# Opening phase before the share loop: preparation of the first projections and of the relative-position bias table

A Trainium2 kernel in Tile, reviewed for correctness before it was run.

## The reference

~~~python
import math
import jax, jax.numpy as jnp
from jax import lax
import numpy as np
D_MODEL = 1024
BATCH = 1
SEQ = 512
DEPTH = 1
HEAD_DIM = 64
DIFF_HEADS = 4
DIFF_V_DIM = 2 * HEAD_DIM
DSA_HEADS = 4
DSA_LATENT = 128
DSA_V_DIM = 64
IDX_HEADS = 8
IDX_DIM = 32
DSA_TOPK_MAX = 256
MOBA_HEADS = 4
MOBA_BLOCK = 256
MOBA_TOPK_MAX = 3
N_BUCKETS = 32
MAX_DISTANCE = 128
N_BIAS_HEADS = DIFF_HEADS + DSA_HEADS + MOBA_HEADS
D_FF = 4 * D_MODEL
Q_BLOCK = 128
MOBA_Q_CHUNK = 32
EPS = 1e-6
A_Q = DIFF_HEADS * 2 * HEAD_DIM
A_K = DIFF_HEADS * 2 * HEAD_DIM
A_V = DIFF_HEADS * DIFF_V_DIM
B_Q = DSA_HEADS * DSA_LATENT
B_KV = DSA_LATENT
B_IQ = IDX_HEADS * IDX_DIM
B_IK = IDX_DIM
B_IW = IDX_HEADS
C_QKV = MOBA_HEADS * HEAD_DIM
G_COLS = 3 * D_MODEL
SPLIT_SIZES = (A_Q, A_K, A_V, B_Q, B_KV, B_IQ, B_IK, B_IW, C_QKV, C_QKV, C_QKV, G_COLS)
IN_COLS = A_Q + A_K + A_V + B_Q + B_KV + B_IQ + B_IK + B_IW + 3 * C_QKV + G_COLS
kernel_name = 'hybrid_gated_diff_dsa_moba_block'
def rmsnorm(x, g):
    xf = x.astype(jnp.float32)
    y = xf * lax.rsqrt(jnp.mean(xf * xf, axis=-1, keepdims=True) + EPS)
    return y.astype(x.dtype) * g
def split_cols(p):
    out = []
    off = 0
    for n in SPLIT_SIZES:
        out.append(p[..., off:off + n])
        off += n
    return out
def t5_bucket(dist):
    max_exact = N_BUCKETS // 2
    n = jnp.maximum(dist, 0)
    nf = jnp.maximum(n, 1).astype(jnp.float32)
    large = max_exact + (jnp.log(nf / max_exact) / math.log(MAX_DISTANCE / max_exact)
                         * (N_BUCKETS - max_exact)).astype(jnp.int32)
    large = jnp.minimum(large, N_BUCKETS - 1)
    return jnp.where(n < max_exact, n, large)
def diff_attention(q, k, v, lam, lam_init, subln_g, bias_a):
    B, S, H = q.shape[0], q.shape[1], q.shape[2]
    E = v.shape[-1]
    kpos = jnp.arange(S)
    scale = HEAD_DIM ** -0.5
    bias_t = bias_a.T
    def block(i):
        q0 = i * Q_BLOCK
        qb = lax.dynamic_slice_in_dim(q, q0, Q_BLOCK, axis=1)
        qpos = q0 + jnp.arange(Q_BLOCK)
        dist = qpos[:, None] - kpos[None, :]
        bias = bias_t[:, t5_bucket(dist)]
        logits = jnp.einsum('bqhmd,bkhmd->bhmqk', qb, k).astype(jnp.float32) * scale + bias[None, :, None]
        logits = jnp.where(dist >= 0, logits, -jnp.inf)
        p = jax.nn.softmax(logits, axis=-1)
        attn = p[:, :, 0] - lam * p[:, :, 1]
        return jnp.einsum('bhqk,bkhe->bqhe', attn.astype(v.dtype), v)
    o = lax.map(block, jnp.arange(S // Q_BLOCK))
    o = jnp.moveaxis(o, 0, 1).reshape(B, S, H, E)
    o = rmsnorm(o, subln_g) * (1.0 - lam_init)
    return o.reshape(B, S, H * E)
def dsa_attention(q_lat, kv_lat, iq, ik, iw, w_uv, bias_b):
    B, S, H, R = q_lat.shape
    topk = min(DSA_TOPK_MAX, S // 4)
    kpos = jnp.arange(S)
    bidx = jnp.arange(B)[:, None, None]
    hidx = jnp.arange(H)[None, None, :, None]
    bias_t = bias_b.T
    idx_scale = (IDX_HEADS ** -0.5) * (IDX_DIM ** -0.5)
    def block(i):
        q0 = i * Q_BLOCK
        qpos = q0 + jnp.arange(Q_BLOCK)
        qb = lax.dynamic_slice_in_dim(q_lat, q0, Q_BLOCK, axis=1)
        iqb = lax.dynamic_slice_in_dim(iq, q0, Q_BLOCK, axis=1)
        iwb = lax.dynamic_slice_in_dim(iw, q0, Q_BLOCK, axis=1)
        causal = qpos[:, None] >= kpos[None, :]
        s_idx = jax.nn.relu(jnp.einsum('bqhd,bkd->bqhk', iqb, ik))
        score = jnp.einsum('bqhk,bqh->bqk', s_idx, iwb).astype(jnp.float32) * idx_scale
        score = jnp.where(causal[None], score, -jnp.inf)
        _, sel = lax.top_k(score, topk)
        dist = qpos[None, :, None] - sel
        valid = dist >= 0
        kv_sel = kv_lat[bidx, sel]
        logits = jnp.einsum('bqhr,bqkr->bqhk', qb, kv_sel).astype(jnp.float32) * (R ** -0.5)
        bias = bias_t[hidx, t5_bucket(dist)[:, :, None, :]]
        logits = jnp.where(valid[:, :, None, :], logits + bias, -jnp.inf)
        p = jax.nn.softmax(logits, axis=-1)
        return jnp.einsum('bqhk,bqkr->bqhr', p.astype(kv_sel.dtype), kv_sel)
    o = lax.map(block, jnp.arange(S // Q_BLOCK))
    o = jnp.moveaxis(o, 0, 1).reshape(B, S, H, R)
    o = jnp.einsum('bshr,hre->bshe', o, w_uv)
    return o.reshape(B, S, H * DSA_V_DIM)
def moba_attention(q, k, v, bias_c):
    B, S, H, Dh = q.shape
    nb = -(-S // MOBA_BLOCK)
    sp = nb * MOBA_BLOCK
    pad = ((0, 0), (0, sp - S), (0, 0), (0, 0))
    k_bh = jnp.pad(k, pad).reshape(B, nb, MOBA_BLOCK, H, Dh).transpose(0, 3, 1, 2, 4)
    v_bh = jnp.pad(v, pad).reshape(B, nb, MOBA_BLOCK, H, Dh).transpose(0, 3, 1, 2, 4)
    k_mean = jnp.mean(k_bh, axis=3)
    topb = min(MOBA_TOPK_MAX, nb)
    bias_t = bias_c.T
    bi = jnp.arange(B)[:, None, None, None]
    hi = jnp.arange(H)[None, :, None, None]
    hi5 = jnp.arange(H)[None, :, None, None, None]
    blk_ids = jnp.arange(nb)
    in_blk = jnp.arange(MOBA_BLOCK)
    scale = Dh ** -0.5
    def chunk(i):
        q0 = i * MOBA_Q_CHUNK
        qpos = q0 + jnp.arange(MOBA_Q_CHUNK)
        j = q0 // MOBA_BLOCK
        qc = lax.dynamic_slice_in_dim(q, q0, MOBA_Q_CHUNK, axis=1).transpose(0, 2, 1, 3)
        gate = jnp.einsum('bhqd,bhnd->bhqn', qc, k_mean).astype(jnp.float32)
        gate = jnp.where(blk_ids < j, gate, -jnp.inf)
        _, sel = lax.top_k(gate, topb)
        sel_valid = sel < j
        k_sel = k_bh[bi, hi, sel]
        v_sel = v_bh[bi, hi, sel]
        lp = jnp.einsum('bhqd,bhqnkd->bhqnk', qc, k_sel).astype(jnp.float32) * scale
        dist_p = qpos[None, None, :, None, None] - (sel[..., None] * MOBA_BLOCK + in_blk)
        lp = lp + bias_t[hi5, t5_bucket(dist_p)]
        lp = jnp.where(sel_valid[..., None], lp, -jnp.inf).reshape(B, H, MOBA_Q_CHUNK, topb * MOBA_BLOCK)
        k_own = lax.dynamic_slice_in_dim(k_bh, j, 1, axis=2)[:, :, 0]
        v_own = lax.dynamic_slice_in_dim(v_bh, j, 1, axis=2)[:, :, 0]
        lo = jnp.einsum('bhqd,bhkd->bhqk', qc, k_own).astype(jnp.float32) * scale
        dist_o = qpos[:, None] - (j * MOBA_BLOCK + in_blk)[None, :]
        lo = jnp.where(dist_o >= 0, lo + bias_t[:, t5_bucket(dist_o)][None], -jnp.inf)
        p = jax.nn.softmax(jnp.concatenate([lp, lo], axis=-1), axis=-1)
        pp = p[..., :topb * MOBA_BLOCK].reshape(B, H, MOBA_Q_CHUNK, topb, MOBA_BLOCK)
        po = p[..., topb * MOBA_BLOCK:]
        o = (jnp.einsum('bhqnk,bhqnkd->bhqd', pp.astype(v.dtype), v_sel)
             + jnp.einsum('bhqk,bhkd->bhqd', po.astype(v.dtype), v_own))
        return o.transpose(0, 2, 1, 3)
    o = lax.map(chunk, jnp.arange(S // MOBA_Q_CHUNK))
    return jnp.moveaxis(o, 0, 1).reshape(B, S, H * Dh)
def setup_inputs(seed: int = 0) -> dict:
    key = jax.random.key(seed)
    ks = jax.random.split(key, 20)
    def nrm(k, shape, s):
        return jax.random.normal(k, shape, jnp.float32) * s
    return {
        'x': nrm(ks[0], (BATCH, SEQ, D_MODEL), 1.0),
        'c': nrm(ks[1], (BATCH, D_MODEL), 1.0),
        'rel_bias': nrm(ks[2], (N_BUCKETS, N_BIAS_HEADS), 0.5),
        'ada_w': nrm(ks[3], (DEPTH, D_MODEL, 6 * D_MODEL), D_MODEL ** -0.5),
        'ada_b': nrm(ks[4], (DEPTH, 6 * D_MODEL), 0.02),
        'norm_mix': 1.0 + nrm(ks[5], (DEPTH, D_MODEL), 0.02),
        'w_in': nrm(ks[6], (DEPTH, D_MODEL, IN_COLS), D_MODEL ** -0.5),
        'gate_b': nrm(ks[7], (DEPTH, G_COLS), 0.02),
        'diff_lambda': nrm(ks[8], (DEPTH, 4, HEAD_DIM), 0.1),
        'diff_subln': 1.0 + nrm(ks[9], (DEPTH, DIFF_V_DIM), 0.02),
        'dsa_kv_norm': 1.0 + nrm(ks[10], (DEPTH, DSA_LATENT), 0.02),
        'dsa_w_uv': nrm(ks[11], (DEPTH, DSA_HEADS, DSA_LATENT, DSA_V_DIM), DSA_LATENT ** -0.5),
        'w_br_a': nrm(ks[12], (DEPTH, A_V, D_MODEL), A_V ** -0.5),
        'w_br_b': nrm(ks[13], (DEPTH, DSA_HEADS * DSA_V_DIM, D_MODEL), (DSA_HEADS * DSA_V_DIM) ** -0.5),
        'w_br_c': nrm(ks[14], (DEPTH, C_QKV, D_MODEL), C_QKV ** -0.5),
        'w_o': nrm(ks[15], (DEPTH, D_MODEL, D_MODEL), D_MODEL ** -0.5),
        'norm_mlp': 1.0 + nrm(ks[16], (DEPTH, D_MODEL), 0.02),
        'w_ff1': nrm(ks[17], (DEPTH, D_MODEL, D_FF), D_MODEL ** -0.5),
        'w_ff2': nrm(ks[18], (DEPTH, D_FF, D_MODEL), D_FF ** -0.5),
        'norm_final': 1.0 + nrm(ks[19], (D_MODEL,), 0.02),
    }
def reference(x, c, rel_bias, ada_w, ada_b, norm_mix, w_in, gate_b, diff_lambda, diff_subln,
              dsa_kv_norm, dsa_w_uv, w_br_a, w_br_b, w_br_c, w_o, norm_mlp, w_ff1, w_ff2,
              norm_final):
    B, S, _ = x.shape
    bias_tab = rel_bias.astype(jnp.float32)
    bias_a = bias_tab[:, :DIFF_HEADS]
    bias_b = bias_tab[:, DIFF_HEADS:DIFF_HEADS + DSA_HEADS]
    bias_c = bias_tab[:, DIFF_HEADS + DSA_HEADS:]
    cond = jax.nn.silu(c)
    for l in range(DEPTH):
        mod = (cond @ ada_w[l] + ada_b[l]).reshape(B, 6, D_MODEL)[:, :, None, :]
        shift1, scale1, gate1 = mod[:, 0], mod[:, 1], mod[:, 2]
        shift2, scale2, gate2 = mod[:, 3], mod[:, 4], mod[:, 5]
        u = rmsnorm(x, norm_mix[l]) * (1.0 + scale1) + shift1
        aq, ak, av, bq, bkv, biq, bik, biw, cq, ck, cv, g = split_cols(u @ w_in[l])
        lam_init = 0.8 - 0.6 * math.exp(-0.3 * l)
        dl = diff_lambda[l].astype(jnp.float32)
        lam = jnp.exp(jnp.sum(dl[0] * dl[1])) - jnp.exp(jnp.sum(dl[2] * dl[3])) + lam_init
        y_a = diff_attention(aq.reshape(B, S, DIFF_HEADS, 2, HEAD_DIM),
                             ak.reshape(B, S, DIFF_HEADS, 2, HEAD_DIM),
                             av.reshape(B, S, DIFF_HEADS, DIFF_V_DIM),
                             lam, lam_init, diff_subln[l], bias_a) @ w_br_a[l]
        y_b = dsa_attention(bq.reshape(B, S, DSA_HEADS, DSA_LATENT),
                            rmsnorm(bkv, dsa_kv_norm[l]),
                            biq.reshape(B, S, IDX_HEADS, IDX_DIM), bik, biw,
                            dsa_w_uv[l], bias_b) @ w_br_b[l]
        y_c = moba_attention(cq.reshape(B, S, MOBA_HEADS, HEAD_DIM),
                             ck.reshape(B, S, MOBA_HEADS, HEAD_DIM),
                             cv.reshape(B, S, MOBA_HEADS, HEAD_DIM), bias_c) @ w_br_c[l]
        gates = jax.nn.sigmoid(g + gate_b[l]).reshape(B, S, 3, D_MODEL)
        merged = gates[:, :, 0] * y_a + gates[:, :, 1] * y_b + gates[:, :, 2] * y_c
        x = x + gate1 * (merged @ w_o[l])
        u2 = rmsnorm(x, norm_mlp[l]) * (1.0 + scale2) + shift2
        h = jnp.square(jax.nn.relu(u2 @ w_ff1[l]))
        x = x + gate2 * (h @ w_ff2[l])
    return rmsnorm(x, norm_final)
_drawn_inputs = setup_inputs
def setup_inputs(seed=0):
    import zlib
    import numpy as np
    out = dict(_drawn_inputs(seed))
    spreads = {}
    factors = {'norm_mix': 5.567,
     'gate_b': 8.0,
     'diff_lambda': 2.851,
     'diff_subln': 34.745,
     'dsa_kv_norm': 8.0,
     'norm_mlp': 11.762,
     'norm_final': 23.559}
    for name, (base, spread) in spreads.items():
        noise = np.random.default_rng([zlib.crc32(name.encode()), seed]).standard_normal(out[name].shape)
        drawn = base * np.exp(spread * noise) if base else spread * noise
        out[name] = __import__('jax').numpy.asarray(drawn.astype(out[name].dtype))
    for name, factor in factors.items():
        out[name] = (out[name] * factor).astype(out[name].dtype)
    return out
~~~

## The kernel before

This version passed the check below.

Parts that the change does not touch are left out, as marked.

~~~python
import math
from collections import deque
from contextlib import ExitStack
from itertools import chain, islice
import numpy as np
import concourse.bass as bass
import concourse.tile as tile
from concourse import mybir
from concourse.masks import make_identity
from concourse._compat import with_exitstack
F32 = mybir.dt.float32
F32R = mybir.dt.float32r
AF = mybir.ActivationFunctionType
ALU = mybir.AluOpType
AX = mybir.AxisListType
PSUM = bass.MemoryType.PSUM
S = 512
D = 1024
NT = 4
KT = 8
NEG = -1.0e30
TAKEN = -3.0e38
EPS = 1e-6
N_BUCKETS = 32
MAX_DISTANCE = 128
# ... lines 26 to 101 left out
def block_kernel(ctx: ExitStack, tc: tile.TileContext, x, c, rel_bias, ada_w, ada_b, norm_mix, w_in,
# ... lines 103 to 109 left out
    const = ctx.enter_context(tc.tile_pool(name="const", bufs=1))
    small = ctx.enter_context(tc.tile_pool(name="small", bufs=8))
    wp = ctx.enter_context(tc.tile_pool(name="wp", bufs=2))
    big = ctx.enter_context(tc.tile_pool(name="big", bufs=4))
    ps = ctx.enter_context(tc.tile_pool(name="ps", bufs=1, space=PSUM))
    dram = ctx.enter_context(tc.tile_pool(name="dram", bufs=1, space=bass.MemoryType.DRAM))
    ctx.enter_context(tc.manual_schedule())
    flow = Flow()
    NEVER = 1 << 30
    banks = {"mm": 2, "S": 3, "T": 1, "O": 2}
    def bank(tag, name):
        return ps.tile([128, 512], F32, tag=tag, name=name, bufs=banks[tag])
    def big_tile(name, dt=F32, shape=(128, 8, 512)):
        return big.tile(list(shape), dt, tag="big", name=name)
    def s1(name, w=1):
        return small.tile([128, w], F32, tag=f"s{w}", name=name)
# ... lines 126 to 157 left out
    NG = 8
    PRODUCTS = (1, 5, 7, 6, 2, 3, 4)
# ... lines 160 to 170 left out
    def fetch(i, pieces=1):
# ... lines 172 to 174 left out
        raw = wp.tile([128, a, b], F32, tag="raw", name=f"raw_{order[i]}")
# ... lines 176 to 179 left out
    def split_hi(i, p, pieces=2, pool=None):
# ... lines 181 to 184 left out
        if p == 0 and pool:
            both = pool.tile([128, 5120], F32R, tag="acc", name=f"hl_{n}")
            parts[n] = tuple(both[:, j * a * b:(j + 1) * a * b].rearrange("p (a b) -> p a b", a=a) for j in range(2))
        elif p == 0:
            parts[n] = (wp.tile([128, a, b], F32R, tag="hi", name=f"hi_{n}"),
                        wp.tile([128, a, b], F32R, tag="lo", name=f"lo_{n}"))
# ... lines 191 to 206 left out
        fetch(i + 2)
        if i + 1 < len(order) and order[i + 1] not in parts:
            flow.at(when[0], lambda: split_hi(i + 1, 0))
            flow.at(when[1], lambda: split_hi(i + 1, 1))
            flow.at(when[2], lambda: split_lo(i + 1, 0))
            flow.at(when[3], lambda: split_lo(i + 1, 1))
        return parts[name]
    crow = const.tile([8, 128], F32, name="crow")
    nc.sync.dma_start(crow, c.rearrange("o (r p) -> (o r) p", p=128))
    ident = const.tile([128, 128], F32, name="ident")
    make_identity(nc, ident)
    eps = const.tile([128, 1], F32, name="eps")
    nc.vector.memset(eps, EPS)
    ones = const.tile([128, 1], F32, name="ones")
    nc.vector.memset(ones, 1.0)
    dl = const.tile([128, 2, 2, 64], F32, name="dl")
    rb = const.tile([33, 12], F32, name="rb")
    nc.vector.memset(rb, 0.0)
    nc.vector.memset(rb[32:33, :], 1.0)
    nc.gpsimd.dma_start(rb[0:32, :], rel_bias)
    C_NM, C_AB, C_GB, C_SUB, C_KVN, C_ALL = 0, 8, 56, 80, 81, 82
    vrow = const.tile([C_ALL, 128], F32, name="vrow")
    small_rows = [(C_NM, norm_mix, 8), (C_AB, ada_b, 48), (C_GB, gate_b, 24), (C_SUB, diff_subln, 1),
                  (C_KVN, dsa_kv_norm, 1)]
    start = ExitStack()
    st = start.enter_context(tc.tile_pool(name="st", bufs=1))
    oh = st.tile([33, 640], F32, name="oh")
    nc.gpsimd.dma_start(oh, onehot)
    xt = big_tile("xt", shape=(128, 4, 1024))
    for t in range(NT):
        nc.sync.dma_start(xt[:, t], x[t * 128:(t + 1) * 128])
    for r0, src, n in small_rows:
        nc.gpsimd.dma_start(vrow[r0:r0 + n], src.rearrange("o (r p) -> (o r) p", p=128))
    QS = order[:3]
    SHARES = ((0, 2), (2, 4), (4, 6), (6, 8))
    ada = {}
    for n in QS:
        pool, tag = (st, "") if n == "b1" else (wp, "raw")
        raws[n] = pool.tile([128, 8, 256], F32, tag=tag or "raw1", name=f"raw_{n}")
    def fetch_share(q):
        k0, k1 = SHARES[q]
        n, c0 = (k1 - k0) * 128, k0 * 128
        ada[q] = st.tile([128, 8, 2, 256], F32, tag="ada", name=f"ada{q}", bufs=2)[:, :, :, 0:n]
        if n == 128:
            for g in range(2):
                for sl in range(2):
                    nc.sync.dma_start(ada[q][:, 4 * g:4 * g + 4, sl, :], rows(ada_w, g * 512, 4, sl * 1024 + c0, n))
        else:
            for k in range(KT):
                nc.sync.dma_start(ada[q][:, k], ada_w[k * 128:(k + 1) * 128, 0:2048].rearrange(
                    "p (s c) -> p s c", s=2)[:, :, c0:c0 + n])
        for name in QS:
            nc.sync.dma_start(raws[name][:, k0:k1], chunks[name][0][:, k0:k1])
    for q in range(2):
        fetch_share(q)
    vcol = const.tile([128, C_ALL], F32, name="vcol")
    cond = const.tile([128, 8], F32, name="cond")
    le = const.tile([128, 2], F32, name="le")
    nlam = const.tile([128, 1], F32, name="nlam")
    lam_init = 0.8 - 0.6 * math.exp(-0.0)
    xnT = big_tile("xnT")
    junk = st.tile([128, 1024], F32, name="junk")
    xss = [s1(f"ss{t}") for t in range(NT)]
    xtp = {}
    def x_square(t):
        nc.scalar.activation(junk, xt[:, t], AF.Square, accum_out=xss[t])
    def x_norm(t):
        nc.scalar.activation(xss[t], xss[t], AF.Sqrt, bias=eps, scale=1.0 / D)
        nc.vector.reciprocal(xss[t], xss[t])
        nc.vector.tensor_scalar(xt[:, t], xt[:, t], xss[t], None, op0=ALU.mult)
    def x_turn(t):
        for g in range(2):
            tp = xtp[t, g] = bank(("S", "O")[g], f"xtp{t}{g}")
            for k in range(4):
                nc.tensor.transpose(tp[:, k * 128:(k + 1) * 128],
                                    xt[:, t, (4 * g + k) * 128:(4 * g + k + 1) * 128], ident)
    def x_copy(t):
        for g in range(2):
            dst = xnT[:, 4 * g:4 * g + 4, t * 128:(t + 1) * 128]
            srcv = xtp[t, g].rearrange("p (k q) -> p k q", k=4)
            if g == 0:
                nc.vector.tensor_copy(dst, srcv)
            else:
                nc.scalar.activation(dst, srcv, AF.Copy)
    ab = const.tile([128, 2, 8], F32, name="ab")
    vmod = vcol[:, C_AB:C_AB + 16].rearrange("p (s k) -> p s k", s=2)
    uh = big_tile("uh", F32R)
    ul = big_tile("ul", F32R)
    gsum = {}
    def mod_sums(q, ks):
        n = 128 * (SHARES[q][1] - SHARES[q][0])
        m = 2 if q else 4
        if 0 in ks:
            gsum[q] = [st.tile([128, 2, 256], F32, tag=f"gsum{i}", name=f"gsum{q}{i}", bufs=2)[:, :, 0:n]
                       for i in range(m)]
        for k in ks:
            acc, src = gsum[q][k % m], ada[q][:, k]
            if k < m:
                nc.scalar.activation(acc, src, AF.Copy, scale=cond[:, k:k + 1])
            else:
                nc.vector.scalar_tensor_tensor(acc, src, cond[:, k:k + 1], acc, op0=ALU.mult, op1=ALU.add)
        if KT - 1 in ks and q:
            nc.vector.tensor_tensor(gsum[q][0], gsum[q][0], gsum[q][1], op=ALU.add)
    def mod_columns(q):
        k0, k1 = SHARES[q]
        nk = k1 - k0
        gps = bank("S", f"gps{q}")
        tiles = gsum[q][:1] if q else gsum[q]
        for i, g in enumerate(tiles):
            if not q:
                warm(5)
            for s in range(2):
                for k in range(nk):
                    nc.tensor.matmul(gps[:, s * nk + k:s * nk + k + 1], g[:, s, k * 128:(k + 1) * 128], ones,
                                     start=i == s == k == 0, stop=i == len(tiles) - 1, skip_group_check=True)
        ks = slice(k0, k1)
        nc.vector.tensor_tensor(ab[:, :, ks], gps[:, 0:2 * nk].rearrange("p (s k) -> p s k", s=2), vmod[:, :, ks],
                                op=ALU.add)
        nc.vector.scalar_tensor_tensor(ab[:, 1, ks], ab[:, 1, ks], 1.0, vcol[:, C_NM + k0:C_NM + k1],
                                       op0=ALU.add, op1=ALU.mult)
    def make_u(dst, k):
        nc.scalar.activation(dst, xnT[:, k], AF.Identity, bias=ab[:, 0, k:k + 1], scale=ab[:, 1, k:k + 1])
    def make_uh(q):
        for k in range(*SHARES[q]):
            make_u(uh[:, k], k)
    def make_ul(q):
        uts = {k: st.tile([128, 512], F32, tag="ut", name=f"ut{k}", bufs=2) for k in range(*SHARES[q])}
        for k, ut in uts.items():
            make_u(ut, k)
        for k, ut in uts.items():
            nc.vector.tensor_tensor(ul[:, k], ut, uh[:, k].bitcast(F32), op=ALU.subtract)
    def split_share(q, names):
        ks = slice(*SHARES[q])
        for n in names:
            if n not in parts and n == "b1":
                both = st.tile([128, 2, 8, 256], F32R, name="hl_b1")
                parts[n] = (both[:, 0], both[:, 1])
            elif n not in parts:
                parts[n] = tuple(wp.tile([128, 8, 256], F32R, tag=t, name=f"{t}_{n}") for t in ("hi", "lo"))
            hi, lo = parts[n]
            nc.scalar.activation(hi[:, ks], raws[n][:, ks], AF.Copy)
            nc.vector.tensor_tensor(lo[:, ks], raws[n][:, ks], hi[:, ks].bitcast(F32), op=ALU.subtract)
    cps = bank("T", "cps")
    nc.tensor.transpose(cps[:, 0:8], crow, ident[0:8, 0:8])
    nc.scalar.activation(cond, cps[:, 0:8], AF.Exp, scale=-1.0)
    nc.scalar.activation(le[:, 0:1], eps, AF.Sqrt)
    nc.vector.tensor_scalar(cond, cond, 1.0, None, op0=ALU.add)
    nc.vector.reciprocal(cond, cond)
    nc.vector.tensor_tensor(cond, cond, cps[:, 0:8], op=ALU.mult)
    for t in range(NT + 2):
        if t < NT:
            x_square(t)
            x_norm(t)
        if t > 1:
            x_copy(t - 2)
        if t == NT - 1:
            mod_sums(0, range(4))
        if t == NT:
            vps = bank("T", "vps")
            nc.tensor.transpose(vps[:, 0:C_ALL], vrow, ident[0:C_ALL, 0:C_ALL])
            nc.scalar.activation(vcol, vps[:, 0:C_ALL], AF.Copy)
        if 0 < t <= NT:
            x_turn(t - 1)
    mod_sums(0, range(4, KT))
    tab = dram.tile([12, 640], F32, name="tab")
    tabw = [dram.tile([4, 128, 640], F32, name=f"tabw{g}") for g in range(3)]
    ts = st.tile([12, 640], F32, name="ts")
    def bias_table():
        for a, b, tag in ((0, 512, "S"), (512, 640, "T")):
            tps = bank(tag, f"tps{a}")
            nc.tensor.matmul(tps[0:12, 0:b - a], rb, oh[:, a:b], start=True, stop=True)
            nc.scalar.activation(ts[:, a:b], tps[0:12, 0:b - a], AF.Copy)
        nc.gpsimd.dma_start(tab, ts)
    first = {n: bank(tag, f"p_{n}") for n, tag in (("kv", "mm"), ("iq0", "mm"), ("iq1", "S"), ("ik", "S"),
                                                   ("bq00", "O"), ("bq01", "O"))}
    def b_part(n, q, ps=(0, 1, 2)):
        wh, wl = parts[QS[n]]
        names = (("kv", 0), ("iq0", 1)), (("iq1", 0), ("ik", 1)), (("bq00", 0), ("bq01", 1))
        for p in ps:
            w, u = ((wh, uh), (wl, uh), (wh, ul))[p]
            products = [(name, j, k) for name, j in names[n] for k in range(*SHARES[q])]
            if n == 0:
                products.sort(key=lambda e: e[2])
            for name, j, k in products:
                nc.tensor.matmul(first[name], w[:, k, j * 128:(j + 1) * 128], u[:, k],
                                 start=k == 0 and p == 0, stop=k == KT - 1 and p == 2)
                yield
    warm_ps = bank("T", "warm")
    def warm(n):
        for _ in range(n):
            nc.tensor.matmul(warm_ps[:, 0:128], ident, ident, start=True, stop=True)
    LAST = len(SHARES) - 1
    mod_columns(0)
    warm(5)
    split_share(0, QS[:1])
    mod_sums(1, (0, 1))
    make_uh(0)
    mod_sums(1, (2, 3))
    split_share(0, QS[1:])
    make_ul(0)
    bias_table()
    def first_two(q):
        return chain(b_part(0, q, (0, 1)), b_part(1, q, (0, 1)), b_part(0, q, (2,)), b_part(1, q, (2,)))
    for q in range(LAST):
        if q + 2 <= LAST:
            fetch_share(q + 2)
        mod_sums(q + 1, range(4, KT))
        rest = b_part(2, q)
        for _ in chain(first_two(q), islice(rest, 4)):
            pass
        split_share(q + 1, QS[:1])
        if q + 2 <= LAST:
            mod_sums(q + 2, (0, 1))
        mod_columns(q + 1)
        make_uh(q + 1)
        if q + 2 <= LAST:
            mod_sums(q + 2, (2, 3))
        split_share(q + 1, QS[1:])
        make_ul(q + 1)
        if q + 1 == LAST:
            fetch(3)
            fetch(4)
        for _ in rest:
            pass
    def spread_bias(g):
        nc.sync.dma_start(tabw[g], bass.AP(tensor=tab.tensor, offset=tab.offset + 4 * g * 640,
                                           ap=[[640, 4], [0, 128], [1, 640]]))
    for _ in first_two(LAST):
        pass
    start.close()
    att = ExitStack()
    at = att.enter_context(tc.tile_pool(name="at", bufs=1))
    def kv_tile(name, dt=F32):
        return at.tile([128, 512], dt, tag="kv", name=name, bufs=14)
    def p_tile(name, dt=F32):
        return at.tile([128, 512], dt, tag="P", name=name, bufs=5)
    def o_tile(name):
        return at.tile([128, 512], F32R, tag="o", name=name, bufs=8)
    def load_bias(h, pool=None, bufs=2):
        tt = (pool or at).tile([128, 512], F32, tag="T", name=f"T{h}", bufs=bufs)
        nc.sync.dma_start(tt, bass.AP(tensor=tabw[h // 4].tensor, offset=tabw[h // 4].offset + (h % 4) * 128 * 640 + 127,
                                      ap=[[639, 128], [1, 512]]))
        return tt
    def proj(name, chunk, j, evac, tag="mm"):
        dst = bank(tag, name)
        wh, wl = parts[chunk]
        cs = slice(j * 128, (j + 1) * 128)
        for k in range(KT):
            nc.tensor.matmul(dst, wh[:, k, cs], uh[:, k], start=k == 0, stop=False)
            yield
            nc.tensor.matmul(dst, wh[:, k, cs], ul[:, k], start=False, stop=False)
            yield
            nc.tensor.matmul(dst, wl[:, k, cs], uh[:, k], start=False, stop=k == KT - 1)
            if k == KT - 1:
                flow.at(2, lambda: evac(dst))
            yield
    def proj_chunk(chunk, evacs, when=(2, 5, 7, 12)):
        use(chunk, when)
        for j in range(2):
            yield from proj(f"p_{chunk}{j}", chunk, j, evacs[j])
    iqx = big_tile("iqx", F32R, (128, 4, 512))
    iqs = big_tile("iqs", F32R, (96, 8, 384))
    kst = at.tile([96, 512], F32R, tag="kst", name="kst")
    kl = p_tile("kl", F32R)
    iwr = p_tile("iwr")
    iw = const.tile([128, 32], F32, name="iw")
    def put_iq(g, p):
        nc.scalar.activation(iqx[:, 2 * g], p, AF.Copy)
        nc.vector.tensor_tensor(iqx[:, 2 * g + 1], p, iqx[:, 2 * g].bitcast(F32), op=ALU.subtract)
        for r in range(4):
            for b, part in enumerate((0, 1, 0)):
                (nc.gpsimd if r < 2 else nc.sync).dma_start(iqs[32 * b:32 * b + 32, 4 * g + r].bitcast(F32),
                                  iqx[32 * r:32 * r + 32, 2 * g + part, 128:512].bitcast(F32))
    put_iq(0, first["iq0"])
    chunk_bq1 = order.index("bq1")
    for pc in range(2):
        split_hi(chunk_bq1, pc)
        split_lo(chunk_bq1, pc)
    kvT = kv_tile("kvT")
    nc.scalar.activation(kvT, first["kv"], AF.Copy)
    p_ik = first["ik"]
    nc.scalar.activation(kst[0:32], p_ik[0:32], AF.Copy)
    nc.vector.tensor_tensor(kl[0:32], p_ik[0:32], kst[0:32].bitcast(F32), op=ALU.subtract)
    nc.scalar.activation(iwr[32:40], p_ik[32:40], AF.Copy, scale=0.0625)
    nc.sync.dma_start(kst[32:64].bitcast(F32), kst[0:32].bitcast(F32))
    nc.sync.dma_start(kst[64:96].bitcast(F32), kl[0:32].bitcast(F32))
    put_iq(1, first["iq1"])
    for _ in b_part(2, LAST):
        pass
    bq = [None] * 4
    def put_bq(i):
        def evac(p):
            bq[i] = kv_tile(f"bq{i}")
            nc.scalar.activation(bq[i], p, AF.Copy, scale=128 ** -0.5)
        return evac
    put_bq(0)(first["bq00"])
    put_bq(1)(first["bq01"])
    def iw_turn():
        iwp = bank("T", "iwp")
        for i in range(1, 4):
            nc.tensor.transpose(iwp[:, 8 * i:8 * i + 8], iwr[32:40, i * 128:(i + 1) * 128], ident[32:40, 32:40])
        nc.vector.tensor_copy(iw[:, 8:32], iwp[:, 8:32])
    cmask = at.tile([128, 512], F32, tag="T", name="cmask", bufs=2)
    nc.gpsimd.memset(cmask, 0.0)
    nc.gpsimd.affine_select(out=cmask, in_=cmask, compare_op=ALU.is_ge, fill=NEG, base=384,
                            pattern=[[-1, 512]], channel_multiplier=1)
    kvt, kvnT = kv_tile("kvt"), kv_tile("kvnT")
    kss = s1("kss", 4)
    kb = {}
    def kv1():
        kb["a"] = bank("T", "tpk")
        for t in range(NT):
            nc.tensor.transpose(kb["a"][:, t * 128:(t + 1) * 128], kvT[:, t * 128:(t + 1) * 128], ident)
    def kv2():
        kjunk = p_tile("kjunk")
        for t in range(NT):
            nc.scalar.activation(kjunk[:, 0:128], kb["a"][:, t * 128:(t + 1) * 128], AF.Square,
                                 accum_out=kss[:, t:t + 1])
        nc.scalar.activation(kss, kss, AF.Sqrt, bias=eps, scale=1.0 / 128)
    def kv3():
        nc.vector.reciprocal(kss, kss)
        for t in range(NT):
            nc.vector.tensor_scalar(kvt[:, t * 128:(t + 1) * 128], kb["a"][:, t * 128:(t + 1) * 128],
                                    kss[:, t:t + 1], None, op0=ALU.mult)
    def kv4():
        kb["b"] = bank("T", "tpk2")
        for t in range(NT):
            nc.tensor.transpose(kb["b"][:, t * 128:(t + 1) * 128], kvt[:, t * 128:(t + 1) * 128], ident)
    def kv5():
        nc.vector.tensor_scalar(kvnT, kb["b"], vcol[:, C_KVN:C_KVN + 1], None, op0=ALU.mult)
    flow.side.extend([kv1, kv2, kv3, lambda: None, kv4, kv5, iw_turn])
    flow.run(proj_chunk("bq1", [put_bq(2), put_bq(3)], (14, 18, 26, 32)))
    sc = [None] + [at.tile([128, 128 * (i + 1)], F32, tag=f"sc{i}", name=f"sc{i}") for i in range(1, 4)]
    rel = {}
    def index_product(h, i):
        def fn():
            w = 128 * (i + 1)
            sp = bank("S", f"is{h}{i}")
            nc.tensor.matmul(sp[:, 0:w], iqs[:, h, (i - 1) * 128:i * 128], kst[:, 0:w], start=True, stop=True)
            r = rel[h, i] = p_tile(f"ir{h}{i}")
            nc.scalar.activation(r[:, 0:w], sp[:, 0:w], AF.Relu)
        return fn
    def index_sum(h, i):
        def fn():
            w = 128 * (i + 1)
            nc.vector.scalar_tensor_tensor(sc[i], rel[h, i][:, 0:w], iw[:, 8 * i + h:8 * i + h + 1],
                                           cmask[:, 512 - w:] if h == 0 else sc[i], op0=ALU.mult, op1=ALU.add)
        return fn
    def best(i):
        def fn():
            rel[i] = s1(f"m8_{i}", 8)
            nc.vector.max(rel[i], sc[i])
        return fn
    def take(i):
        return lambda: nc.vector.match_replace(sc[i], rel[i], sc[i], TAKEN)
    def mask(i):
        return lambda: nc.vector.tensor_scalar(sc[i], sc[i], TAKEN, NEG, op0=ALU.not_equal, op1=ALU.mult)
    pairs = [(h, i) for h in range(8) for i in range(1, 4)]
    for n in range(len(pairs) + 2):
        if n < len(pairs):
            flow.fill.append(index_product(*pairs[n]))
        if n >= 2:
            flow.fill.append(index_sum(*pairs[n - 2]))
    for rnd in range(16):
        for i in range(1, 4):
            flow.fill.append(best(i))
        for i in range(1, 4):
            flow.fill.append(take(i))
    flow.fill.extend([mask(i) for i in range(1, 4)])
    flow.every = 2
    cx = {}
    def put_c(j, k):
        def evac(p):
            t = cx[j, k] = kv_tile(f"c{j}{k}")
            nc.scalar.activation(t, p, AF.Copy, scale=0.125 if j == 0 else 1.0)
            if j == 2:
                flow.at(9, lambda: turn(t, k))
        return evac
    def turn(t, k):
        tp = bank("T", f"cvp{k}")
        for q in range(NT):
            nc.tensor.transpose(tp[:, q * 128:(q + 1) * 128], t[:, q * 128:(q + 1) * 128], ident)
        cx[2, k] = kv_tile(f"cv{k}")
        nc.scalar.activation(cx[2, k], tp, AF.Copy)
    nc.sync.dma_start(dl, bass.AP(tensor=diff_lambda.tensor, offset=diff_lambda.offset,
                                  ap=[[0, 128], [128, 2], [64, 2], [1, 64]]))
    def lam():
        nc.vector.tensor_tensor(dl[:, :, 0, :], dl[:, :, 0, :], dl[:, :, 1, :], op=ALU.mult)
        nc.vector.tensor_reduce(le, dl[:, :, 0, :], axis=AX.X, op=ALU.add)
        nc.scalar.activation(le, le, AF.Exp)
        nc.vector.scalar_tensor_tensor(nlam, le[:, 1:2], -lam_init, le[:, 0:1], op0=ALU.add, op1=ALU.subtract)
    bias = {}
    mo = ExitStack()
    mt = mo.enter_context(tc.tile_pool(name="mt", bufs=1))
    for j in range(3):
        if j == 2:
            flow.side.append(lam)
        gen = proj_chunk(f"c{j}", [put_c(j, 0), put_c(j, 1)])
        flow.run(flow.paced(gen, 32, NEVER) if j == 2 else gen)
        if j == 1:
            for h in (8, 9):
# ... lines 608 to 622 left out
    def pt_copy(name, tp, w):
        pt = at.tile([128, 512], F32, tag="PT", name=f"PT{name}", bufs=2)
# ... lines 625 to 753 left out
    M = zs["c"]
# ... lines 755 to 761 left out
    PAIR = ((0, 3, 6, 12), (50, 54, 58, 62))
# ... lines 763 to 770 left out
    ap_ = att.enter_context(tc.tile_pool(name="ada", bufs=1))
    mod = dram.tile([4, 1024], F32, name="mod")
    todo = [(g, q, k) for g in range(2) for q in range(4) for k in range(KT)]
    ach, accs = {}, {}
    def ada_fetch(n):
        if n < len(todo):
            g, q, k = todo[n]
            c0 = 2048 + g * 2048 + q * 512
            ach[n] = ap_.tile([128, 512], F32, tag="ch", name=f"adch{n}", bufs=4)
            nc.sync.dma_start(ach[n], ada_w[k * 128:(k + 1) * 128, c0:c0 + 512])
    def ada_step(n):
        def fn():
            g, q, k = todo[n]
            ada_fetch(n + 3)
            if k == 0 and q == 0:
                accs[g] = ap_.tile([128, 4, 512], F32, tag="acc", name=f"adacc{g}")
# ... lines 787 to 793 left out
    def ada_rows(g):
        def fn():
            mb = mbs[g] = ap_.tile([128, 512], F32, tag="mb", name=f"mb{g}", bufs=1)
# ... lines 797 to 822 left out
    wuv = const.tile([128, 4, 64], F32, name="wuv")
# ... lines 824 to 826 left out
    def make_tm(h, i):
        if i > 0:
            w = 128 * (i + 1)
            tms[h, i] = at.tile([128, 512], F32, tag="tm", name=f"tm{h}{i}", bufs=2)
# ... lines 831 to 916 left out
    oss = const.tile([128, 4, NT], F32, name="oss")
    oats = {}
    def diff_end(h):
# ... lines 920 to 925 left out
        def f2():
            junk = at.tile([128, 512], F32, tag="tm", name=f"oj{h}", bufs=2)
# ... lines 928 to 944 left out
    def diff_split(h):
        of = at.tile([128, 512], F32, tag="tm", name=f"of{h}", bufs=2)
# ... lines 947 to 975 left out
    post = ctx.enter_context(tc.tile_pool(name="post", bufs=1))
    mixing = ExitStack()
    mx = mixing.enter_context(tc.tile_pool(name="mx", bufs=1))
    def bcast(pool, name, src):
        t = pool.tile([128, 1024], F32, name=f"bc_{name}")
        nc.gpsimd.dma_start(t, bass.AP(tensor=src.tensor, offset=src.offset, ap=[[0, 128], [1, 1024]]))
        return t
    x1 = mx.tile([128, 4, 1024], F32, name="x1")
    x1d = dram.tile([S, D], F32, name="x1d")
# ... lines 985 to 989 left out
    b2 = mx.tile([128, 8], F32, name="b2")
# ... lines 991 to 997 left out
    def put_x1(h):
        def evac(t, p):
            xs, ss = x1[:, t, hs(h)], sq[t]
            tt = mx.tile([128, 512], F32, tag="t5", name=f"ot{h}{t}", bufs=3)
# ... lines 1002 to 1017 left out
    def norm2(t):
        r = sq[t][:, 1:2]
        nc.vector.reciprocal(r, r)
        for g in range(2):
            tn = tns[t, g] = mx.tile([128, 512], F32, tag="tn", name=f"tn{t}{g}", bufs=4)
# ... lines 1023 to 1083 left out
    HE, HA = (t.rearrange("p (l i s c) -> p l i s c", l=2, i=4, s=2) for t in (he, ha))
# ... lines 1085 to 1087 left out
    def begin_strassen():
        mixing.close()
        sb.append(strassen.enter_context(tc.tile_pool(name="sb", bufs=1)))
        R["HQ"] = sb[0].tile([128, 2, 4, 3, 256], F32R, name="hq")
        for n in ("11", "12", "21", "22"):
            R[n] = sb[0].tile([128, 4, 512], F32, name=f"w2_{n}")
# ... lines 1094 to 1104 left out
    def t3(s, pc):
        if pc == 0:
            T3[s] = raws[f"p{s}7"] = wp.tile([128, 4, 512], F32, tag="raw", name=f"t3_{s}")
# ... lines 1108 to 1131 left out
    def put_a(g, f, p):
        i = (4 * (g % 2) + f) // 2
        pv = p.rearrange("p (s c) -> p s c", s=2)
        if f % 2 == 0:
            e = ef["e"] = sb[0].tile([128, 3, 256], F32, tag="e", name=f"e{g}{f}")
# ... lines 1137 to 1142 left out
        else:
            e = ef["e"]
            o = sb[0].tile([128, 5, 256], F32, tag="o", name=f"o{g}{f}")
# ... lines 1146 to 1187 left out
    def end_strassen():
        strassen.close()
        fin = ctx.enter_context(tc.tile_pool(name="fin", bufs=1))
        x1f = fin.tile([128, 4, 1024], F32, name="x1f")
# ... lines 1192 to 1207 left out
    def put_h(g, f, p):
        ht = hts[g]
        r = fin.tile([128, 512], F32, tag="r", name=f"r{g}{f}", bufs=2)
# ... lines 1211 to 1217 left out
    def last_sum(t, p, c0, n):
        a = part_of(t, c0, n)
        tt = fin.tile([128, 512], F32, tag="t5", name=f"xt{t}{c0}", bufs=3)
# ... lines 1221 to 1224 left out
    def last_half(t, p):
        last_sum(t, p, 0, 512)
        fs = fsq[t]
        outs[t] = fin.tile([128, 1024], F32, tag="ot", name=f"out{t}", bufs=3)
# ... lines 1229 to 1282 left out
    blocks.append(post.tile([128, 5120], F32, tag="acc", name="acc").rearrange("p (b t c) -> p b t c", b=5, t=2))
# ... lines 1284 to 1295 left out
_INS = ['x', 'c', 'rel_bias', 'ada_w', 'ada_b', 'norm_mix', 'w_in', 'gate_b', 'diff_lambda', 'diff_subln',
        'dsa_kv_norm', 'dsa_w_uv', 'w_br_a', 'w_br_b', 'w_br_c', 'w_o', 'norm_mlp', 'w_ff1', 'w_ff2',
        'norm_final']
_OUTS = [((1, 512, 1024), 'float32')]
def kernel(**inputs):
# ... lines 1301 to 1305 left out
    for name, a in given:
        arrays[f"in_{name}_dram"] = a
        args.append(nc.dram_tensor(f"in_{name}_dram", a.shape, mybir.dt.from_np(a.dtype), kind="ExternalInput").ap())
    for i, (shape, dtype) in enumerate(_OUTS):
        args.append(nc.dram_tensor(f"out_{i}_dram", shape, mybir.dt.from_np(np.dtype(dtype)),
# ... lines 1311 to 1316 left out
~~~

## The change

The opening of the kernel computes the modulation columns for the first share, splits the first weights into high and low parts, and builds the high and low parts of the normalised input. The change takes the bias-table step out of this stretch, so the engines go from `make_ul(0)` straight to the first projection products. That removes two small matmuls, two ScalarE copies and one DRAM store from a latency-critical section. The attention branches still take their bias through the spread copies `tabw` and the skewed loads of `load_bias`.

~~~diff
--- before.py
+++ after.py
@@ -403,9 +403,8 @@
     make_uh(0)
     mod_sums(1, (2, 3))
     split_share(0, QS[1:])
     make_ul(0)
-    bias_table()
     def first_two(q):
         return chain(b_part(0, q, (0, 1)), b_part(1, q, (0, 1)), b_part(0, q, (2,)), b_part(1, q, (2,)))
     for q in range(LAST):
         if q + 2 <= LAST:
~~~

## The check

The check is the build for the chip, then a run in the instruction-level simulator with its race detector on. The run must end, and the outputs must be finite and agree with the reference within bounds. The ways it can end:

A. it passes
B. a data race: two accesses to the same memory (SBUF, PSUM or DRAM) that nothing orders, a PSUM bank conflict among them
C. a semaphore race: a wait that different increments can meet, or an increment or clear that is not ordered with a wait and can change what the wait sees
D. deadlock or hang: instructions wait on each other for ever, whether the build finds the cycle, the simulator stops, or the run times out
E. NaN or inf turns up in an output or on the way
F. wrong values: finite, but they differ from the reference by more than the check allows
G. a read of memory that was never written or still holds another tile's data, or an access out of bounds
H. the build refuses the kernel: no space, an operand or instruction that the hardware rules do not allow, or a check of the builder such as low-precision accumulation
I. the chip stops the program with an error

## The review, before the run

The only edit deletes the call `bias_table()` between `make_ul(0)` and the share loop. The questions are what that call produced, who consumes it, and whether the bank and slot rotation still works.

**What the call produced.** `bias_table` multiplies `rb` by `oh` in two pieces, 512 and 128 columns. It copies both into `ts` and ends with `nc.gpsimd.dma_start(tab, ts)`. That is the only visible write to `tab`, a DRAM tile of [12, 640].

**Could another call exist in the elided lines?** `ts` and `oh` live in pool `st`, which `start.close()` releases. A call should therefore most likely fall between the definition and `start.close()`, and that whole stretch is shown. The first visible `flow.run` comes after the close, so a deferred call through `flow.side` would use a released pool. No other call is plausible.

**Who reads it.** `spread_bias(g)` issues `nc.sync.dma_start(tabw[g], bass.AP(tensor=tab.tensor, ...))` with `ap=[[640, 4], [0, 128], [1, 640]]`. This reads four rows of `tab` for each g, so all 12 rows over g = 0..2. `load_bias` then reads `tabw[h // 4]` at offset 127 with partition step 639 for each head. The elided code clearly calls both: `for h in (8, 9):` under `j == 1` is the start of the bias loads, and `bias` is a dictionary of them.

**Consequence.** `tab` now has a reader and no writer. If `tab` gets its slot at its first write, the read in `spread_bias` refers to a tile that never got one. If the build lets it through, the simulator holds NaN in those bytes. The NaN would be copied into `tabw`, then into the T tiles, then into every attention logit. No later line fills `tab` or masks its content, so this is the place that deserves the least trust.

The remaining doubt is how the failure is reported. It could be a read of unwritten memory, a NaN found on the way, or a refusal when the scheduler meets an unallocated tile.

**Checked and found safe:**
- PSUM tag "S" (3 banks): `tps0` drops out of the rotation. `p_iq1` and `p_ik` hold two banks, and `gps1` to `gps3` pass through the third, as before.
- PSUM tag "T" (1 bank): `tps512` drops out. `warm_ps` is last written by `warm(5)` before the loop, since `mod_columns` warms only when `not q`. The next T user simply follows it.
- Tags "mm" and "O": untouched. `b_part` still opens each accumulator with `start=k == 0 and p == 0` and closes it with `stop=k == KT - 1 and p == 2`.
- `oh` and `rb` are still loaded and now have no reader, which is harmless. `ts` is declared and never written or read, so it needs no slot.
- `uh`, `ul`, `ab`, `gsum` and `ada`: the order of `mod_columns`, `make_uh`, `split_share` and `make_ul` is unchanged.
- Semaphores are Tile's own. The deleted instructions take their waits and increments with them, so no count is left unmet.
- Race: with no writer of `tab`, no pair of accesses is unordered. `tabw` still has its write in `spread_bias` before the loads.
- Deadlock: fewer tiles compete for S and T, so no new cycle arises.
- Numerics: if DRAM happened to read as zeros, the bias would vanish. With `rel_bias` of spread 0.5, that would give finite but wrong attention weights.

Chances: A 2%, B 1%, C 1%, D 3%, E 20%, F 4%, G 58%, H 10%, I 1%.

Forecast: G.

## The result

The version produced NaN or inf.

~~~text
NonfiniteError: tab_232 has 327680 nan elements, 100%
~~~

## The repair

A later version passed the same check. Against the failing version:

~~~diff
--- before.py
+++ after.py
@@ -347,42 +347,42 @@
             nc.scalar.activation(hi[:, ks], raws[n][:, ks], AF.Copy)
             nc.vector.tensor_tensor(lo[:, ks], raws[n][:, ks], hi[:, ks].bitcast(F32), op=ALU.subtract)
     cps = bank("T", "cps")
     nc.tensor.transpose(cps[:, 0:8], crow, ident[0:8, 0:8])
     nc.scalar.activation(cond, cps[:, 0:8], AF.Exp, scale=-1.0)
     nc.scalar.activation(le[:, 0:1], eps, AF.Sqrt)
     nc.vector.tensor_scalar(cond, cond, 1.0, None, op0=ALU.add)
     nc.vector.reciprocal(cond, cond)
     nc.vector.tensor_tensor(cond, cond, cps[:, 0:8], op=ALU.mult)
-    for t in range(NT + 2):
-        if t < NT:
-            x_square(t)
-            x_norm(t)
-        if t > 1:
-            x_copy(t - 2)
-        if t == NT - 1:
-            mod_sums(0, range(4))
-        if t == NT:
-            vps = bank("T", "vps")
-            nc.tensor.transpose(vps[:, 0:C_ALL], vrow, ident[0:C_ALL, 0:C_ALL])
-            nc.scalar.activation(vcol, vps[:, 0:C_ALL], AF.Copy)
-        if 0 < t <= NT:
-            x_turn(t - 1)
-    mod_sums(0, range(4, KT))
     tab = dram.tile([12, 640], F32, name="tab")
     tabw = [dram.tile([4, 128, 640], F32, name=f"tabw{g}") for g in range(3)]
     ts = st.tile([12, 640], F32, name="ts")
     def bias_table():
         for a, b, tag in ((0, 512, "S"), (512, 640, "T")):
             tps = bank(tag, f"tps{a}")
             nc.tensor.matmul(tps[0:12, 0:b - a], rb, oh[:, a:b], start=True, stop=True)
             nc.scalar.activation(ts[:, a:b], tps[0:12, 0:b - a], AF.Copy)
         nc.gpsimd.dma_start(tab, ts)
+    bias_table()
+    for t in range(NT + 2):
+        if t < NT:
+            x_square(t)
+            x_norm(t)
+        if t > 1:
+            x_copy(t - 2)
+        if t == NT - 1:
+            vps = bank("T", "vps")
+            nc.tensor.transpose(vps[:, 0:C_ALL], vrow, ident[0:C_ALL, 0:C_ALL])
+            nc.scalar.activation(vcol, vps[:, 0:C_ALL], AF.Copy)
+            mod_sums(0, range(4))
+        if 0 < t <= NT:
+            x_turn(t - 1)
+    mod_sums(0, range(4, KT))
     first = {n: bank(tag, f"p_{n}") for n, tag in (("kv", "mm"), ("iq0", "mm"), ("iq1", "S"), ("ik", "S"),
                                                    ("bq00", "O"), ("bq01", "O"))}
     def b_part(n, q, ps=(0, 1, 2)):
         wh, wl = parts[QS[n]]
         names = (("kv", 0), ("iq0", 1)), (("iq1", 0), ("ik", 1)), (("bq00", 0), ("bq01", 1))
         for p in ps:
             w, u = ((wh, uh), (wl, uh), (wh, ul))[p]
             products = [(name, j, k) for name, j in names[n] for k in range(*SHARES[q])]
             if n == 0:
~~~

## Which parts matter

Each of these was run through the same check:

- only the part of the repair at lines 380 to 380 (from `first = {n: bank(tag, f"p_{n}") for n, tag in (("kv", "mm"), ("iq0", "`) of the failing version: passed the check

## Why

The change deletes one line, `bias_table()`, and that call was the only writer of the DRAM tile `tab`. The function ends with `nc.gpsimd.dma_start(tab, ts)`, which stores the twelve bias rows. No other line shown stores to `tab`. A call in the left-out lines is unlikely too. `ts` and `oh` belong to pool `st`, which `start.close()` releases, so a call after that close is unlikely, and everything from the function's definition to that close is printed.

The reader stayed. `spread_bias(g)` issues `nc.sync.dma_start(tabw[g], bass.AP(tensor=tab.tensor, offset=tab.offset + 4 * g * 640, ap=[[640, 4], [0, 128], [1, 640]]))`. It takes four rows of 640 and repeats each row 128 times through the zero step.

The message comes from that read. `tab` holds 12 × 640 = 7680 elements, so a count of 327680 cannot be the tile itself. The source pattern has 4 × 128 × 640 = 327680 elements, exactly the number reported. `tabw[g]` has the same size but is named `tabw0` to `tabw2`, so the name `tab_232` points to the source.

Simulated memory that was never written holds NaN, and no instruction had written `tab`. Every element of the pattern was therefore NaN, hence "100%". The run stopped while reading `tab`, before any attention value came into question.

The repair calls `bias_table()` right after its definition, ahead of the normalisation loop. The loop and `mod_sums(0, range(4, KT))` are moved below it, and the `vps` transpose goes from trip `t == NT` to trip `t == NT - 1`.

The run of a part decides which lines count. That part is the insertion before `first = {n: bank(tag, ...`: the call `bias_table()`, then the loop and the `mod_sums` line. Taken alone it leaves the earlier loop in place, so that program does the normalisation twice. By the code this changes little. A row that already has mean square near 1 is divided by a root near 1, and the modulation sums are formed again from the same `ada[0]`. The run passed. In the inserted text only `bias_table()` writes `tab`, so that line is the cure.

The deletion of the earlier loop, its new place after the table, and the earlier trip for `vps` have nothing to do with the fault. They change order and avoid the doubled work. The version before the change points the same way. It passed with `vps` at `t == NT` and with `bias_table()` after `make_ul(0)`, so putting back that one line is the smallest repair, and its result is already shown.

This cures the fault and does not merely silence the check. `tab` again holds the product of `rb` and `oh`, and the spread copies get real bias rows.

The evidence does not settle which `g` was read first, because the calls of `spread_bias` are left out. It does not show what the number 232 counts. It also does not show what the output would have been had the run gone on. No run separates the inserted call from the inserted loop; that `bias_table()` alone would do at the new place is not run.

## On a chip

The fault would do harm on a chip as well: `spread_bias` would copy whatever bytes lay in that DRAM region, and the attention bias would have no connection with `rel_bias`. Whether those bytes would be finite is not shown. This rests on the code, which has a reader of `tab` and no writer; no chip run is shown.

## The review in hindsight

The review named the cause and chose another letter. It found that `tab` "now has a reader and no writer", named `spread_bias` as the reader, and used the release of pool `st` to argue against a hidden call. All of that held.

The step that went wrong was the choice of symptom. It wrote that "the read in `spread_bias` refers to a tile that never got one", and weighed the outcome as a refused read of unwritten memory. The run shows that the missing write did not stop the build, and that the read went through to NaN bytes.

The review had the right path in its next sentence: "the simulator holds NaN in those bytes". Never-written memory is filled with NaN, and here the plain DMA from `tab`, an F32 tile in DRAM, showed up first as non-finite data.

It also followed the NaN to "every attention logit", while the run stopped at the source of the first step in that chain. Counting the source pattern, 4 × 128 × 640 elements, would have shown how large the first NaN read would be.

The list of safe places was not contradicted by the runs.

## What to carry to other kernels

When a call is removed, list every tile that its body writes and search for readers of each; a DRAM staging tile such as `tab` can have its reader far away, behind a hand-built access pattern. Use the lifetime of the pools in the removed body only as a hint to whether another call could still exist. In a non-finite report, compare the element count with the access pattern as well as with the tile: here 4 × 128 × 640 identified the reading DMA.
